# A change to a kernel

A Trainium2 kernel in raw Bass. Each change is traced through the code before it is run; then its result is given, and at the end why.

## The inputs

From the reference program:

~~~python
D_MODEL = 1024
BATCH = 1
SEQ = 128
DEPTH = 2
DEC_BATCH = 1
DEC_SEQ = 512
PAST_LEN = 128
GRID_W = 64
EPS = 1e-6
Q_BLOCK = 128
ROPE_BASE = 10000.0
CHUNK = 128
SG_WIDTH = 512
SG_GROUPS = 8
SG_GROUP_DIM = SG_WIDTH // SG_GROUPS
DIFF_HEADS = 4
DIFF_HEAD_DIM = 64
DIFF_WIDTH = DIFF_HEADS * 2 * DIFF_HEAD_DIM
NA_HEADS = 8
NA_HEAD_DIM = 64
NA_WIDTH = NA_HEADS * NA_HEAD_DIM
NA_WIN_R = 8
NA_WIN_C = 16
FNET_GROUPS = 4
FNET_WIDTH = D_MODEL
FNET_GROUP_DIM = FNET_WIDTH // FNET_GROUPS
N_BRANCH = 4
IN_SIZES = (SG_WIDTH, SG_WIDTH, SG_WIDTH,
            DIFF_WIDTH, DIFF_WIDTH, DIFF_WIDTH, DIFF_WIDTH,
            NA_WIDTH, NA_WIDTH, NA_WIDTH, NA_WIDTH,
            FNET_WIDTH, N_BRANCH * D_MODEL)
IN_WIDTH = sum(IN_SIZES)
IN_SPLITS = tuple(int(v) for v in np.cumsum(IN_SIZES)[:-1])
kernel_name = "hybrid_diffusion_gated_branches_step"
~~~

The reference program's inputs, by name, type and shape:

~~~text
x_prompt: float32 [1, 128, 1024]
x_sample: float32 [1, 512, 1024]
cache_diff_k: float32 [1, 2, 128, 4, 128]
cache_diff_v: float32 [1, 2, 128, 4, 128]
cache_na_k: float32 [1, 2, 128, 8, 64]
cache_na_v: float32 [1, 2, 128, 8, 64]
c: float32 [1, 1024]
c_ctx: float32 [1024]
w_mod: float32 [2, 1024, 3072]
b_mod: float32 [2, 3072]
g_pre: float32 [2, 1024]
g_post: float32 [2, 1024]
w_in: float32 [2, 1024, 10752]
sg_norm_g: float32 [2, 512]
sg_w: float32 [2, 8, 128, 128]
sg_b: float32 [2, 8, 128]
diff_lam_q1: float32 [2, 64]
diff_lam_k1: float32 [2, 64]
diff_lam_q2: float32 [2, 64]
diff_lam_k2: float32 [2, 64]
diff_subln_g: float32 [2, 128]
na_rpb: float32 [2, 8, 15, 31]
w_proj_sg: float32 [2, 512, 1024]
w_proj_diff: float32 [2, 512, 1024]
w_proj_na: float32 [2, 512, 1024]
w_proj_fnet: float32 [2, 1024, 1024]
w_out: float32 [2, 1024, 1024]
~~~

## The kernel

This version passes the check below. Parts that the changes do not touch are left out, as marked.

~~~python
from contextlib import ExitStack
import concourse.bass as bass
from concourse import mybir
F32 = mybir.dt.float32
F32R = mybir.dt.float32r
ALU = mybir.AluOpType
ACT = mybir.ActivationFunctionType
AX_X = mybir.AxisListType.X
P = 128
D_MODEL = 1024
DEPTH = 2
SEQ = 128
DEC = 512
NTOK = DEC + SEQ
TILES = NTOK // P
KT = D_MODEL // P
# ... lines 17 to 19 left out
SLOT = 1024
# ... lines 21 to 26 left out
FOLDED = NYQ + SEQ
# ... lines 28 to 33 left out
NEG = -1.0e30
WIN = 256
SPAN = WIN + P
SHRINK, CLAMP, OVERFLOW = 2.0 ** -8, 2.0 ** 58, 2.0 ** 112
SIGNALS = {
# ... lines 39 to 87 left out
    ("TP", "diff", True): {"atready": 1, "tpready": 1},
    ("PV", "diff", True): {"pvfree": 1, "pvready": 1},
    ("NR", 0): {"chain": 3},
    ("M", 0): {"dready": 1, "free": 1},
    ("NR", 1): {"chain": 3, "epsd": 1, "powd": 1},
# ... lines 93 to 99 stand in the diff
    ("F", "nq"): {"dready": 1, "free": 1},
    ("F", "nk"): {"dready": 1, "free": 1},
    ("S", "na", True, 0): {"expd": 1, "nmax": 1, "sready": 1},
    ("S", "na", False, 0): {"expd": 1, "nmax": 1, "sadd": 1, "sready": 1},
# ... lines 104 to 139 left out
def interleave(units, fillers):
    out, put, at, places = [], 0, 0, units.count(None)
# ... lines 142 to 155 left out
def differential():
    units = [(f, 0, t) for f in range(4) for t in range(TILES)]
    out, late = [], []
    for u, (f, hh, t) in enumerate(units):
# ... lines 160 to 167 left out
        late = []
        if f and t < 3:
            out.append(("NR", "diff", f - 1, t))
        if f and t == 3:
            late = [("YT", "diff", f - 1)]
    u = len(units) - 1
    out += [("TP", "diff", u, *units[u]), ("PV", "diff", u, *units[u])] + late
# ... lines 175 to 196 stand in the diff
    s = []
    dm = iter([("DM", n) for n in range(DEFERRED)] if l == 0 else [])
    some = lambda n: [d for _, d in zip(range(n), dm)]
# ... lines 200 to 209 left out
    rest = interleave(differential(), parts([("F", "dgate", f) for f in range(4)] + branch(0)))
    before = rest.index(("P", 0, 2))
    for n, step in enumerate(rest):
        s.append(step)
# ... lines 214 to 220 stand in the diff
            between += [("F", n, f + 1) for n in ("nq", "nk", "nv")] + [("VT", f + 1)]
        between += [("F", "ngate", f)]
    s += interleave(neighbourhood(), parts(between + branch(1))) + [("VO", "nv"), ("KO",)]
    s += [("FENCE",), ("LFN",), ("MODG",)]
# ... lines 225 to 237 left out
def plan():
# ... lines 239 to 249 left out
    V = lambda *pj: [("T", "sgv", p, j) for p, j in pj]
# ... lines 251 to 309 left out
class Plan:
    def __init__(self):
        self.seq = plan()
        self.steps = [s for _, s in self.seq]
        self.layer = [l for l, _ in self.seq]
        self.at = {(l, s): i for i, (l, s) in enumerate(self.seq)}
# ... lines 316 to 321 left out
        for i, (l, step) in enumerate(self.seq):
# ... lines 323 to 368 left out
        self.unit = {(s[0], s[1], s[2]): s for s in self.steps if s[0] in ("S", "TP", "PV")}
        self.before, total = [], {}
# ... lines 371 to 378 left out
        step = self.steps[i]
# ... lines 380 to 384 left out
    def signals(self, i):
        out = dict(SIGNALS.get(variant(self.steps[i]), {}))
# ... lines 387 to 400 stand in the diff
class Count:
    def __init__(self):
        self.i, self.mine, self.passed = 0, {}, {}
    def at(self, i):
# ... lines 405 to 408 left out
    def before(self, name):
        return PLAN.before[self.i].get(name, 0)
    def step(self, name, step=None, k=None, layer=None):
        layer = PLAN.layer[self.i] if layer is None else layer
        i = self.i if step is None else PLAN.at[layer, step]
        return PLAN.before[i].get(name, 0) + (PLAN.signals(i).get(name, 0) if k is None else k)
# ... lines 415 to 420 left out
def program(nc, A, O):
    with ExitStack() as ctx:
        def sb(name, shape, dt=F32):
            return ctx.enter_context(nc.sbuf_tensor(name, shape, dt))
# ... lines 425 to 438 left out
        whi = sb("whi", [P, SPLITS, SLOT], F32R)
        wlo = sb("wlo", [P, SPLITS, SLOT], F32R)
        z = sb("z", [P, NTOK])
        gate_m = sb("gate_m", [P, 2, NTOK])
# ... lines 443 to 448 stand in the diff
        amul = sb("amul", [P, KT, 2])
        ggate = sb("ggate", [P, KT, 2])
        bmod = sb("bmod", [P, DEPTH, MODS])
        gpre = sb("gpre", [P, DEPTH, KT])
        gpost = sb("gpost", [P, DEPTH, KT])
# ... lines 454 to 480 left out
        QT, KTt, cK, V, cV = (R1[n] for n in ("QT", "KTt", "cK", "V", "cV"))
        tabs, AB, ABn, Vs = (R1[n] for n in ("tabs", "AB", "ABn", "Vs"))
        stage2, lamv, G, Pm, AT, yb, qr, rt = (R2[n] for n in ("stage2", "lamv", "G", "Pm", "AT", "yb", "qr", "rt"))
        ropeC, ropeS, nko, EO, fgate = (R2[n] for n in ("ropeC", "ropeS", "nko", "EO", "fgate"))
        grow, xres, diag, junk = R1["grow"], R2["xres"], R2["diag"], R2["junk"]
# ... lines 486 to 499 left out
        both = diag[:].rearrange("p k c -> p (k c)")
        less, more = both[:, 0:FOLDED], both[:, 512:512 + FOLDED]
        def tab(name, rows=P):
            return tabs[0:rows, TABS[name]]
        def pos(name):
# ... lines 505 to 512 stand in the diff
            return ps[:, 2 * b:2 * b + 2, 0:HALF]
        def dflat(b, n=NTOK):
# ... lines 515 to 526 left out
        def _(sp):
            for j in range(4):
                sp.dma_start(staged(j), A["w_mod"][:, j, :]).then_inc(sems["wm12"], 16)
            for j in range(TILES):
                sp.dma_start(X[:, j, :], A["x_sample"][j * P:(j + 1) * P, :] if j < 4 else A["x_prompt"]).then_inc(sems[f"xload{j}"], 16)
            count = Count()
            def load_entry(e):
# ... lines 534 to 538 left out
                        sp.wait_ge(sems["dmod"], 2 * (n + 1))
                sp.dma_start(raw[:, e % RAWS, :], A["wstream"][e]).then_inc(sems[f"raw{e % RAWS}"], 16)
            for j in range(4, 4 + len(FIRST)):
# ... lines 542 to 548 stand in the diff
                sp.dma_start(dst, src).then_inc(sems["pro"], 16)
            for e in range(RAWS, len(PLAN.stream)):
                load_entry(e)
# ... lines 552 to 554 left out
        def _(pool):
# ... lines 556 to 601 left out
        def _(act_e):
# ... lines 603 to 615 left out
            if True:
# ... lines 617 to 625 left out
                def load(dst, src, name="load"):
                    act_e.dma_start(dst, src).then_inc(sems[name], 16)
# ... lines 628 to 633 left out
                for i, (layer, step) in enumerate(PLAN.seq):
# ... lines 635 to 648 left out
                            act_e.wait_ge(sems["yout"], count.step("yout", ("Yb", j), layer=layer - 1))
# ... lines 650 to 655 left out
                    elif kind == "H":
# ... lines 657 to 660 left out
                        act_e.wait_ge(sems["chain"], count.step("chain", ("MOD",)))
# ... lines 662 to 664 left out
                        for k in range(4):
                            ins = act_e.activation(h3[:, k, :], ps[:, 5 + 2 * j % 3, k * P:(k + 1) * P], ACT.Identity,
                                                   bias=modv[:, k, c:c + 1], scale=amul[:, k, c:c + 1])
# ... lines 668 to 672 left out
                    elif kind == "HK":
# ... lines 674 to 683 left out
                        act_e.activation(hT[:, 0, k, :], h[:, 0:NTOK], ACT.Copy).then_inc(sems["hhi"], 1)
# ... lines 685 to 689 left out
                    elif kind == "LSG":
                        act_e.wait_ge(sems["htp"], count.before("htp"))
                        if layer:
                            act_e.wait_ge(sems["store"], count.before("store"))
# ... lines 694 to 696 left out
                    elif kind == "LAT":
                        load(cK[:], A["cache_dk"][layer])
                        load(cV[:], A["cache_dv"][layer])
                        load(ropeC[:], A["rope_c"])
                        load(ropeS[:], A["rope_s"])
# ... lines 702 to 708 stand in the diff
                        j = step[1]
                        act_e.wait_ge(sems["tready"], count.step("tready", ("T", "sgv", 3, j)) if layer else
                                      count.step("tready", ("TK", KT - 1), j + 1))
                        squares(ps[:, j, :], junk[:, 0:512], ss[:, 1, j:j + 1])
                    elif kind == "QT":
                        dst, j = (QT, KTt)[step[1] == "dk"], step[2]
# ... lines 715 to 721 left out
                    elif kind == "VO":
                        if step[1] == "nv":
                            act_e.wait_ge(sems[PLAN.free(layer, ("VT", 3))], count.step(PLAN.free(layer, ("VT", 3)), ("VT", 3)))
                        load(O["new_diff_v" if step[1] == "dv" else "new_na_v"][layer], V[:, 4, :], "store")
                    elif kind == "KO":
                        act_e.wait_ge(sems["qtready"], count.step("qtready"))
                        act_e.activation(nko[:], ps[:, 6, :], ACT.Copy).then_inc(sems["kout"], 1)
                        act_e.wait_ge(sems["kout"], count.own("kout"))
                        load(O["new_na_k"][layer], nko[:], "store")
                    elif kind == "F":
                        name, f = step[1], step[2]
                        act_e.wait_ge(sems["dready"], count.step("dready"))
                        if name in ("nq", "nk", "nv"):
                            dst = {"nq": QT, "nk": KTt, "nv": G}[name]
                            scale = 0.125 if name == "nq" else 1.0
                            grid = by_columns(dst[:, f, 0:DEC])
# ... lines 738 to 747 left out
                        elif name != "sgu":
                            if name == "sgg":
                                dst = sgate[:, f % 2, :]
                                if f >= 2:
                                    act_e.wait_ge(sems["zfull"], count.step("zfull", ("SG", f - 2)))
                            elif name == "fgate":
                                dst = fgate[:, f % 2, :]
                                if f >= 2:
                                    act_e.wait_ge(sems["zfull"], count.step("zfull", ("FB", f // 2 - 1)))
                            else:
                                dst = G[:, f, :]
                            act_e.activation(halves(dst), dsplit(b), ACT.Tanh, scale=0.5).then_inc(sems["tanhd"], 1)
# ... lines 760 to 766 left out
                    elif kind == "FB":
# ... lines 768 to 770 left out
                            act_e.wait_ge(sems["chain"], count.step("chain", ("FB", g - 1), 2))
                        act_e.activation(Vs[:], ps[:, 2 * b + 1, 0:FOLDED], ACT.Copy).then_inc(sems["vcopied"], 1)
                        act_e.wait_ge(sems["vcopied"], count.own("vcopied"))
                        for half in range(2):
# ... lines 775 to 783 stand in the diff
                        if name == "diff":
                            n = P if t == 4 else NTOK
                            dst, src = Pm[:, slot, 0:n], scores[:, 0:n]
                        else:
                            n = P if t == 4 else SPAN
                            dst, src = near[:, u % 2, 0:n], ps[:, 4 + u % 2, 0:n]
                            if u >= 4:
                                act_e.wait_ge(sems["stat"], count.step("stat", PLAN.unit["PV", name, u - 4]))
                        if u >= 2:
                            act_e.wait_ge(sems["tpready"], count.step("tpready", PLAN.unit["TP", name, u - 2]))
                        act_e.wait_ge(sems["nmax"], count.step("nmax"))
                        act_e.activation(dst, src, ACT.Exp,
                                         bias=nmax[:, slot:slot + 1], accum_out=esum[:, slot:slot + 1]).then_inc(sems["expd"], 1)
                        act_e.wait_ge(sems["expd"], count.own("expd"))
                    elif kind == "TP":
                        _, name, u, f, hh, t = step
                        n = P if t == 4 else NTOK if name == "diff" else SPAN
                        src = turned[:, 0:n] if name == "diff" else ps[:, 6 + u % 2, 0:n]
# ... lines 802 to 808 stand in the diff
                        act_e.wait_ge(sems["dready"], count.step("dready"))
                        if m >= 2:
                            last = ("P", step[1], m - 2)
# ... lines 812 to 817 left out
                    elif kind == "MX":
                        k = step[1]
                        act_e.wait_ge(sems["mixd"], count.step("mixd", ("P", 3, k)))
# ... lines 821 to 823 left out
                    elif kind == "GR":
                        act_e.wait_ge(sems["dready"], count.step("dready"))
                        act_e.activation(grow[:, step[1], :], dflat(PLAN.buf[i], 1024), ACT.Copy).then_inc(sems[f"free{b}"], 1)
                        act_e.wait_ge(sems[f"free{b}"], count.own(f"free{b}"))
                    elif kind == "LEND":
                        names = ("x_sample", "x_prompt") if layer == 0 else ("y_sample", "y_prompt")
                        if layer:
                            act_e.wait_ge(sems["store"], count.step("store", ("Yb", TILES - 1), layer=layer - 1))
                        of = A if layer == 0 else O
# ... lines 833 to 844 left out
                        act_e.wait_ge(sems["yout"], count.step("yout"))
# ... lines 846 to 849 left out
        def _(dve):
# ... lines 851 to 867 left out
            if True:
# ... lines 869 to 873 left out
                for i, (layer, step) in enumerate(PLAN.seq):
# ... lines 875 to 885 left out
                                          ALU.add).then_inc(sems["chain"], 1)
                        dve.wait_ge(sems["chain"], count.own("chain"))
                        dve.scalar_tensor_tensor(amul[:], modv[:, KT:2 * KT, :], 1.0,
                                                 gpre[:, layer, :].unsqueeze(2).to_broadcast([P, KT, 2]), ALU.add, ALU.mult).then_inc(sems["chain"], 1)
                        dve.wait_ge(sems["chain"], count.own("chain"))
# ... lines 891 to 893 left out
                                          bmod[:, layer, 2 * KT:3 * KT].unsqueeze(2).to_broadcast([P, KT, 2]), ALU.add).then_inc(sems["chain"], 1)
                        dve.wait_ge(sems["chain"], count.own("chain"))
                        dve.tensor_tensor(ggate[:], modv[:, 2 * KT:3 * KT, :],
                                          gpost[:, layer, :].unsqueeze(2).to_broadcast([P, KT, 2]), ALU.mult).then_inc(sems["chain"], 1)
                        dve.wait_ge(sems["chain"], count.own("chain"))
# ... lines 899 to 905 left out
                    elif kind == "DK":
# ... lines 907 to 912 left out
                        if k == 0:
                            dve.wait_ge(sems["modready"], 1)
                            dve.tensor_tensor(modv[:, 0:4, :], ps[:, 5, 0:8].rearrange("p (k c) -> p k c", c=2),
                                              bmod[:, 0, 0:4].unsqueeze(2).to_broadcast([P, 4, 2]), ALU.add).then_inc(sems["modk"], 1)
# ... lines 917 to 920 left out
                            dve.wait_ge(sems["modk"], count.own("modk"))
                        dve.scalar_tensor_tensor(amul[:, k, :], mods[:, 0, 2 * (KT + k):2 * (KT + k) + 2], bmod1[:, k:k + 1],
# ... lines 923 to 929 stand in the diff
                                                         1.0, 0.0, ALU.mult, ALU.add, lam[:, l, 2 + n:3 + n]).then_inc(sems["lamdot"], 1)
                                dve.wait_ge(sems["lamdot"], 2 * l + n + 1)
                        dve.wait_ge(sems["lamexp"], 1)
                        for l in range(DEPTH):
                            dve.tensor_tensor(lam[:, l, 6:7], lam[:, l, 1:2], lam[:, l, 0:1], ALU.subtract).then_inc(sems["chain"], 1)
                            dve.wait_ge(sems["chain"], count.own("chain"))
                            dve.tensor_tensor(lam[:, l, 6:7], lam[:, l, 6:7], lam[:, l, 4:5], ALU.subtract).then_inc(sems["chain"], 1)
                            dve.wait_ge(sems["chain"], count.own("chain"))
                            dve.tensor_scalar(subln[:, l:l + 1], subln[:, l:l + 1], lam[:, l, 5:6], 0.5, ALU.mult, ALU.mult).then_inc(sems["chain"], 1)
                            dve.wait_ge(sems["chain"], count.own("chain"))
# ... lines 940 to 971 left out
                        dve.wait_ge(sems["load"], count.step("load", ("LSG",)))
# ... lines 973 to 985 left out
                            dve.wait_ge(sems["load"], count.step("load", ("LAT",)))
# ... lines 987 to 1007 left out
                                                  ropeC[:, j, :].unsqueeze(1).to_broadcast([P, 8, DH]), ALU.mult).then_inc(sems["chain"], 1)
                                dve.wait_ge(sems["chain"], count.own("chain"))
# ... lines 1010 to 1020 left out
                                        ins.then_inc(sems["chain"], 1)
                                        dve.wait_ge(sems["chain"], count.own("chain"))
                                dve.tensor_tensor(qr[:, j, :], rt[:, 0, :], rt[:, 1, :], ALU.add).then_inc(sems["rope"], 1)
                                dve.wait_ge(sems["rope"], count.own("rope"))
                    elif kind == "F":
                        name, f = step[1], step[2]
                        if name in ("dgate", "ngate", "sgg", "fgate"):
                            dst = {"sgg": sgate[:, f % 2, :], "fgate": fgate[:, f % 2, :]}.get(name, G[:, f % 4, :])
# ... lines 1029 to 1032 left out
                        elif name == "sgu":
# ... lines 1034 to 1036 left out
                            dst = halves(sgate[:, f % 2, :])
                            dve.scalar_tensor_tensor(dst, dsplit(b), 0.5, dst, ALU.mult, ALU.mult).then_inc(sems[f"free{b}"], 1)
# ... lines 1039 to 1044 left out
                    elif kind == "SG":
                        f = step[1]
                        dve.wait_ge(sems["dready"], count.step("dready"))
                        dve.tensor_tensor(z[:].rearrange("p (n t) -> p n t", n=TILES),
                                          dflat(b).rearrange("p (n t) -> p n t", n=TILES),
                                          bsb[:, f, :].unsqueeze(1).to_broadcast([P, TILES, P]), ALU.add).then_inc(sems[f"free{b}"], 1)
                        dve.wait_ge(sems[f"free{b}"], count.own(f"free{b}"))
                        last = ("F", "sgu", f)
                        dve.wait_ge(sems[PLAN.free(layer, last)], count.step(PLAN.free(layer, last), last))
                        dve.tensor_tensor(z[:], z[:], sgate[:, f % 2, :], ALU.mult).then_inc(sems["zfull"], 1)
# ... lines 1055 to 1064 stand in the diff
                        if name == "diff":
# ... lines 1066 to 1075 stand in the diff
                        dve.wait_ge(sems["nmax"], count.own("nmax"))
                        if m == 1:
                            n, slot, r = P if t == 4 else NTOK, 2 * u % 4, u % 4 * 2
                            dve.wait_ge(sems["expd"], count.step("expd"))
                            dve.reciprocal(rsum[:, r:r + 2], esum[:, slot:slot + 2]).then_inc(sems["stat"], 1)
                            dve.wait_ge(sems["stat"], count.own("stat"))
                            if True:
                                dve.scalar_tensor_tensor(comb_c[:, 0:1], rsum[:, r + 1:r + 2], lam[:, layer, 6:7],
                                                         esum[:, slot:slot + 1], ALU.mult, ALU.mult).then_inc(sems["chain"], 1)
                                dve.wait_ge(sems["chain"], count.own("chain"))
# ... lines 1086 to 1088 left out
                    elif kind == "PV":
                        _, name, u, f, hh, t = step
                        r = (u % 4) * 2
                        if f >= 2 and t in (0, 4):
                            dve.wait_ge(sems["dready"], count.step("dready", ("YT", name, f - 2)))
                        if name == "na":
                            dve.wait_ge(sems["expd"], count.step("expd", PLAN.unit["S", name, u]))
                            dve.reciprocal(rsum[:, r:r + 1], esum[:, u % 4:u % 4 + 1]).then_inc(sems["stat"], 1)
                            dve.wait_ge(sems["stat"], count.own("stat"))
                        dve.wait_ge(sems["pvready"], count.step("pvready"))
                        if name == "diff":
                            dve.tensor_scalar(yb[:, f % 2, t, :], out_pv, rsum[:, r:r + 1], None, ALU.mult).then_inc(sems["pvfree"], 1)
                            dve.wait_ge(sems["pvfree"], count.own("pvfree"))
                        else:
                            dve.tensor_scalar(yb[:, f % 2, t, hh * 64:hh * 64 + 64], ps[:, 6 + u % 2, SPAN:SPAN + 64],
                                              rsum[:, r:r + 1], 0.5, ALU.mult, ALU.mult).then_inc(sems["pvfree"], 1)
                            dve.wait_ge(sems["pvfree"], count.own("pvfree"))
# ... lines 1106 to 1110 left out
                            dve.tensor_scalar(z3, y3, SHRINK, CLAMP, ALU.mult, ALU.min).then_inc(sems["chain"], 1)
                            dve.wait_ge(sems["chain"], count.own("chain"))
                            dve.tensor_scalar(z3, z3, -CLAMP, None, ALU.max).then_inc(sems["chain"], 1)
                            dve.wait_ge(sems["chain"], count.own("chain"))
                            dve.tensor_tensor(z[:], z[:], z[:], ALU.mult).then_inc(sems["chain"], 1)
                            dve.wait_ge(sems["chain"], count.own("chain"))
                        elif part == 1:
                            dve.tensor_reduce(ss[:, 0, 0:TILES], z3, AX_X, ALU.add).then_inc(sems["chain"], 1)
                            dve.wait_ge(sems["chain"], count.own("chain"))
                            dve.tensor_scalar(finite[:, 0:TILES], ss[:, 0, 0:TILES], OVERFLOW, None, ALU.is_lt).then_inc(sems["chain"], 1)
                            dve.wait_ge(sems["chain"], count.own("chain"))
                            dve.tensor_scalar(ss[:, 0, 0:TILES], ss[:, 0, 0:TILES], OVERFLOW, 1.0 / (SHRINK * SHRINK * P),
                                              ALU.min, ALU.mult).then_inc(sems["chain"], 1)
                            dve.wait_ge(sems["chain"], count.own("chain"))
# ... lines 1125 to 1128 left out
                            dve.tensor_tensor(rstd[:, 0:TILES], rstd[:, 0:TILES], finite[:, 0:TILES], ALU.mult).then_inc(sems["chain"], 1)
                            dve.wait_ge(sems["chain"], count.own("chain"))
# ... lines 1131 to 1141 left out
                                              ALU.mult).then_inc(sems["chain"], 1)
                            dve.wait_ge(sems["chain"], count.own("chain"))
# ... lines 1144 to 1149 left out
                            dve.wait_ge(sems["load"], count.step("load", ("LFN",)))
# ... lines 1151 to 1153 left out
                                              ALU.add).then_inc(sems["chain"], 1)
# ... lines 1155 to 1180 left out
                    elif kind == "FB":
                        g = step[1]
                        dve.wait_ge(sems["vcopied"], count.step("vcopied"))
                        U, row = ps[:, 2 * b, 0:FOLDED], ps[0:1, 4 + g % 2, 0:FOLDED]
# ... lines 1185 to 1247 left out
        def _(pe):
# ... lines 1249 to 1259 left out
            if True:
# ... lines 1261 to 1265 left out
                for i, (layer, step) in enumerate(PLAN.seq):
# ... lines 1267 to 1279 left out
                    if kind == "H":
                        j = step[1]
                        pe.wait_ge(sems["xn"], count.step("xn", ("Xb", j)))
                        for a in range(2):
# ... lines 1284 to 1286 left out
                            for k in range(4):
                                at = (4 * a + k) * P
# ... lines 1289 to 1315 left out
                    elif kind == "T" and len(step) == 4:
                        _, name, part, j = step
# ... lines 1318 to 1354 left out
                    elif kind in ("F", "M", "P", "PART"):
                        whole = step[1] if kind == "PART" else step
                        small = whole[0] == "P" and whole[1] < 3
                        src, base, at, ks = (act if whole[0] == "P" else hT), 0, 0, KT
                        if small:
                            base, at, ks = 4 * (whole[1] % 2), 4 * (whole[2] % 2), 4
# ... lines 1361 to 1374 left out
                    elif kind == "SG":
                        f = step[1]
                        if f == 0:
                            pe.wait_ge(sems["load"], count.step("load", ("LSG",)))
                            pe.wait_ge(sems["tfree"], count.before("tfree"))
# ... lines 1380 to 1385 left out
                    elif kind == "QT":
# ... lines 1387 to 1391 left out
                        if PLAN.before[i].get("qtfree", 0) >= 2:
                            pe.wait_ge(sems["qtfree"], PLAN.before[i]["qtfree"] - (0 if j == 0 else 1))
# ... lines 1394 to 1396 left out
                    elif kind == "KO":
                        pe.wait_ge(sems["atready"], count.before("atready"))
                        pe.wait_ge(sems["pvfree"], count.before("pvfree"))
                        for f in range(4):
                            ins = pe.transpose(ps[:, 6, f * P:(f + 1) * P], KTt[:, f, DEC:NTOK], ident[:])
# ... lines 1402 to 1411 stand in the diff
                            if name == "diff":
                                pe.wait_ge(sems["load"], count.step("load", ("LAT",)))
                            else:
                                pe.wait_ge(sems["bias"], count.step("bias", ("E", 0)))
                        if name == "na" and t == 4 and hh == 0:
                            for last in (("F", "nq", f), ("F", "nk", f)):
                                pe.wait_ge(sems[PLAN.free(layer, last)], count.step(PLAN.free(layer, last), last))
# ... lines 1419 to 1433 stand in the diff
                            pe.matmul(scores[:, 0:DEC], q, KTt[row:row + 64, f, 0:DEC], start=True, stop=True)
                            ins = pe.matmul(scores[:, DEC:NTOK], q, cK[row:row + 64, f, :], start=True, stop=True)
                        ins.then_inc(sems["sready"], 1)
                    elif kind == "TP":
                        _, name, u, f, hh, t = step
                        slot = (2 * u) % 4 if name == "diff" else u % 2
                        if name == "diff":
                            pe.wait_ge(sems["comb"], count.step("comb", ("S", name, u, f, hh, t, 1)))
                        else:
                            pe.wait_ge(sems["expd"], count.step("expd", ("S", name, u, f, hh, t, 0)))
                        if name == "na" and u >= 2:
                            pe.wait_ge(sems["atready"], count.step("atready", PLAN.unit["TP", name, u - 2]))
                            pe.wait_ge(sems["pvfree"], count.step("pvfree", PLAN.unit["PV", name, u - 2]))
                        elif count.before("pvfree"):
                            pe.wait_ge(sems["atready"], count.before("atready"))
                            pe.wait_ge(sems["pvfree"], count.before("pvfree"))
                        dst, src = (turned, Pm[:, slot, :]) if name == "diff" else (ps[:, 6 + u % 2, :], near[:, u % 2, :])
                        for c in range(1 if t == 4 else 5 if name == "diff" else 3):
                            ins = pe.transpose(dst[:, c * P:(c + 1) * P], src[:, c * P:(c + 1) * P], ident[:])
                        ins.then_inc(sems["tpready"], 1)
                    elif kind == "PV":
                        _, name, u, f, hh, t = step
                        wide = P if name == "diff" else 64
                        c0 = f * P + hh * 64
                        pe.wait_ge(sems["atready"], count.step("atready", ("TP", name, u, f, hh, t)))
# ... lines 1459 to 1468 stand in the diff
                        f = step[1]
                        last = ("F", "nv", f)
# ... lines 1471 to 1474 left out
                    elif kind == "YT":
                        f = step[2]
                        if step[1] == "diff":
                            pe.wait_ge(sems["nrm"], count.step("nrm", ("NR", "diff", f, 2)))
                        else:
                            pe.wait_ge(sems["pvfree"], count.before("pvfree"))
                        for t in range(TILES):
                            at = t * P + 64 if step[1] == "na" and t < 4 else t * P
# ... lines 1483 to 1532 left out
def constants(np):
# ... lines 1534 to 1559 left out
                       ("alt", alt[None]), ("pick", np.eye(P, GROUPS)), ("sign", sign)):
        tabs[:, TABS[name]] = part
    _, dc, inside = window(np)
# ... lines 1563 to 1569 stand in the diff
    }
def window(np):
    q, k = np.arange(P), np.arange(WIN)
# ... lines 1573 to 1576 left out
    dc, inside = [], []
# ... lines 1578 to 1617 left out
def kernel(**inputs):
# ... lines 1619 to 1636 left out
    wide = x["w_mod"][0, :, 0:512].reshape(KT, P, 512).transpose(1, 0, 2).reshape(P, 4, SLOT)
# ... lines 1638 to 1649 left out
    dr, dc, _ = window(np)
# ... lines 1651 to 1653 left out
    A = {k: nc.dram_tensor(f"in_{k}", arrays[f"in_{k}"].shape, F32, kind="ExternalInput").ap() for k in a}
    outs = {"y_prompt": (SEQ, D_MODEL), "y_sample": (DEC, D_MODEL), "new_diff_k": (DEPTH, SEQ, 512),
            "new_diff_v": (DEPTH, SEQ, 512), "new_na_k": (DEPTH, SEQ, 512), "new_na_v": (DEPTH, SEQ, 512)}
    O = {k: nc.dram_tensor(f"out_{k}", s, F32, kind="ExternalOutput").ap() for k, s in outs.items()}
# ... lines 1658 to 1663 left out
~~~

## The check

Each version is built for the chip and then run in the instruction-level simulator with its race detector on. The run must end, and the outputs must be finite and agree with the reference within bounds. A version can fail by a data race, a semaphore race, a deadlock, NaN or inf, wrong values, a read of memory that it has not written, or a refusal by the build. The simulator fills memory that was never written with NaN and refuses most reads of bytes that still belong to an earlier tile.

## Change 1, to the kernel above

~~~diff
--- before.py
+++ after.py
@@ -93,7 +93,7 @@
     ("NR", 2): {"chain": 1, "nrm": 5},
     ("P", 0): {"dready": 1, "free": 1},
     ("YT", "diff"): {"acthi": 1, "actlo": 1, "dready": 1, "free": 1},
-    ("LNA",): {"load": 48},
+    ("LNA",): {"load": 32},
     ("F", "nv"): {"dready": 1, "free": 1},
     ("VT",): {"dready": 1, "free": 1},
     ("E",): {"bias": 1, "bload": 16},
@@ -175,22 +175,25 @@
     out += [("NR", "diff", 3, p) for p in range(3)]
     return out + [None] * 3 + [("YT", "diff", 3)]
 def neighbourhood():
-    units = [(f, hh, t) for f in range(4) for hh in range(2) for t in [4, 0, 1, 2, 3]]
+    units = [(f, hh, t) for f in range(4) for t in [4, 0, 1, 2, 3] for hh in range(2)]
+    both = lambda kind, u: [(kind, "na", n, *units[n]) for n in (u, u + 1)]
     out, late = [], []
-    for u, (f, hh, t) in enumerate(units):
-        if t == 4 and 2 * f + hh < 7:
-            out.append(("E", 2 * f + hh + 1))
-        out += [("S", "na", u, f, hh, t, 0), None]
+    for u in range(0, len(units), 2):
+        f, _, t = units[u]
+        if t == 4 and f < 3:
+            out += [("E", 2 * f + 2), ("E", 2 * f + 3)]
+        out += [s + (0,) for s in both("S", u)]
         if u:
-            out.append(("TP", "na", u - 1, *units[u - 1]))
-        if u >= 2:
-            out.append(("PV", "na", u - 2, *units[u - 2]))
-        out += late
+            out += both("TP", u - 2)
+        out.append(None)
+        if u:
+            out += both("PV", u - 2)
+        out += late + [None]
         late = []
-        if u >= 2 and units[u - 2][0] != units[u - 1][0]:
-            late = [("YT", "na", units[u - 2][0])]
-    u = len(units) - 1
-    out += [("TP", "na", u, *units[u]), ("PV", "na", u - 1, *units[u - 1]), None, ("PV", "na", u, *units[u])]
+        if u and units[u - 2][0] != f:
+            late = [("YT", "na", f - 1)]
+    u = len(units) - 2
+    out += both("TP", u) + [None] + both("PV", u)
     return out + [None] * 2 + [("YT", "na", 3)]
 def layer_middle(l):
     T = lambda name: [("T", name, p) for p in range(4)]
@@ -214,7 +217,7 @@
         if step[0] == "S" and n < before:
             s += some(1)
     assert not some(1)
-    s += [("FENCE",), ("LNA",), ("E", 0), ("F", "nq", 0), ("F", "nk", 0), ("F", "nv", 0), ("VT", 0)]
+    s += [("FENCE",), ("LNA",), ("E", 0), ("E", 1), ("F", "nq", 0), ("F", "nk", 0), ("F", "nv", 0), ("VT", 0)]
     between = []
     for f in range(4):
         if f < 3:
@@ -387,14 +390,14 @@
         if "free" in out:
             out[f"free{self.buf[i]}"] = out.pop("free")
         if "bload" in out:
-            out[f"bload{self.steps[i][1] % 2}"] = out.pop("bload")
+            out[f"bload{self.steps[i][1] % 4}"] = out.pop("bload")
         return out
 PLAN = Plan()
 SLOTS = PLAN.slots
 SEMS = ["raw0", "raw1", "hi", "lo", "used", "dready", "free0", "free1", "tready", "tfree", "sready", "sadd", "nmax", "expd",
         "stat", "comb", "tpready", "atready", "pvready", "pvfree", "nrm", "epsd", "powd", "xss", "xn", "zfull", "ysum",
         "acthi", "actlo", "fold", "vcopied", "rope", "qtready", "qtfree", "tanhd", "htp", "hfree", "hhi", "hlo", "dmod",
-        "load", "bload0", "bload1", "store", "bias", "kout", "diag", "yout", "chain", "mixd",
+        "load", "bload0", "bload1", "bload2", "bload3", "store", "bias", "kout", "diag", "yout", "chain", "mixd",
         "first", "crow", "pro", "early", "xload0", "xload1", "xload2", "xload3", "xload4", "setup", "tanhc", "silu", "rows",
         "modk", "moddot", "modrow", "modcopied", "modready", "lamdot", "lamexp", "hfreed"] + [f"wm{n}" for n in range(13)]
 UNFENCED = {"raw0", "raw1", "hi", "lo", "used"}
@@ -443,6 +446,7 @@
         ident = sb("ident", [P, P])
         ones = sb("ones", [P, P])
         subln = sb("subln", [P, DEPTH])
+        colmask = sb("colmask", [P, 64])
         mods = sb("mods", [P, DEPTH, 2 * MODS])
         bmod1 = sb("bmod1", [P, KT])
         modv = sb("modv", [P, MODS, 2])
@@ -505,8 +509,9 @@
             return tab(name).rearrange("p (a c) -> p a c", a=2)
         pflat = Pm[:].rearrange("p a c -> p (a c)")
         near = pflat[:, 0:2 * SPAN].rearrange("p (a c) -> p a c", a=2)
-        ebias = pflat[:, 2 * SPAN:2 * SPAN + 1024].rearrange("p (a c) -> p a c", a=2)
-        wmask = pflat[:, 2 * SPAN + 1024:2 * SPAN + 1536]
+        spill = AT[:].rearrange("p a c -> p (a c)")[:, 768:1280]
+        ebias = [pflat[:, 2 * SPAN + 512 * n:2 * SPAN + 512 * n + 512] for n in range(3)] + [spill]
+        turned_sb = AT[:].rearrange("p a c -> p (a c)")[:, 0:768].rearrange("p (a c) -> p a c", a=2)
         ps = ctx.enter_context(nc.psum_tensor("ps", [P, 8, 512], F32))
         sems = {n: ctx.enter_context(nc.semaphore(n)) for n in SEMS}
         def dsplit(b):
@@ -542,7 +547,7 @@
                 sp.dma_start(staged(j), A["w_mod"][:, j, :]).then_inc(sems[f"wm{j - 4}"], 16)
                 if j in (4, 6):
                     load_entry(j // 2 - 2)
-            for dst, src in ((gpost[:], A["g_post"]),
+            for dst, src in ((gpost[:], A["g_post"]), (colmask[:], A["colmask"]),
                              (subln[:], A["diff_subln_g"]),
                              (lamv[:], A["lam_vecs"].partition_broadcast(P)),
                              (lam[:, :, 4:6], A["lam_init"].partition_broadcast(P))):
@@ -702,7 +707,6 @@
                     elif kind == "LNA":
                         load(cK[:], A["cache_nk"][layer])
                         load(cV[:], A["cache_nv"][layer])
-                        load(wmask, A["colmask"])
                     elif kind == "LFN":
                         load(tabs[:], A["dft"])
                     elif kind == "VS":
@@ -775,9 +779,9 @@
                             act_e.wait_ge(sems["zfull"], count.step("zfull", k=half + 1))
                             operand_hi(2 * g + half, z[:], act)
                     elif kind == "E":
-                        if step[1]:
+                        if step[1] >= 4:
                             act_e.wait_ge(sems["sadd"], count.before("sadd"))
-                        load(ebias[:, step[1] % 2, :], A["rpb"][layer, step[1]], f"bload{step[1] % 2}")
+                        load(ebias[step[1] % 4], A["rpb"][layer, step[1]], f"bload{step[1] % 4}")
                     elif kind == "S":
                         _, name, u, f, hh, t, m = step
                         slot = (2 * u + m) % 4 if name == "diff" else u % 4
@@ -802,7 +806,8 @@
                         if u >= 2:
                             act_e.wait_ge(sems["pvready"], count.step("pvready", PLAN.unit["PV", name, u - 2]))
                         act_e.wait_ge(sems["tpready"], count.step("tpready"))
-                        act_e.activation(AT[:, u % 2, 0:n], src, ACT.Copy).then_inc(sems["atready"], 1)
+                        dst = AT[:, u % 2, 0:n] if name == "diff" else turned_sb[:, u % 2, 0:n]
+                        act_e.activation(dst, src, ACT.Copy).then_inc(sems["atready"], 1)
                         act_e.wait_ge(sems["atready"], count.own("atready"))
                     elif kind == "M":
                         m = step[2]
@@ -923,7 +928,7 @@
                                                  gpre[:, 0, k:k + 1].to_broadcast([P, 2]), ALU.add, ALU.mult).then_inc(sems["modk"], 1)
                         dve.wait_ge(sems["modk"], count.own("modk"))
                     elif kind == "LAM":
-                        dve.wait_ge(sems["pro"], 16 * 4)
+                        dve.wait_ge(sems["pro"], 16 * 5)
                         for l in range(DEPTH):
                             for n in range(2):
                                 dve.tensor_tensor_reduce(lamv[:, l, 2 * n, :], lamv[:, l, 2 * n, :], lamv[:, l, 2 * n + 1, :],
@@ -1055,10 +1060,11 @@
                         dve.wait_ge(sems["zfull"], count.own("zfull"))
                         operand_lo(f, z[:], act)
                     elif kind == "E":
-                        if step[1] == 0:
-                            dve.wait_ge(sems["load"], count.step("load", ("LNA",)))
-                        dve.wait_ge(sems[f"bload{step[1] % 2}"], count.step(f"bload{step[1] % 2}"))
-                        dve.tensor_tensor(ebias[:, step[1] % 2, :], ebias[:, step[1] % 2, :], wmask, ALU.add).then_inc(sems["bias"], 1)
+                        name = f"bload{step[1] % 4}"
+                        dve.wait_ge(sems[name], count.step(name))
+                        grid = ebias[step[1] % 4].rearrange("p (c r a) -> p c r a", c=8, a=8)
+                        dve.tensor_tensor(grid, grid, colmask[:].rearrange("p (c a) -> p c a", c=8).unsqueeze(2).to_broadcast([P, 8, 8, 8]),
+                                          ALU.add).then_inc(sems["bias"], 1)
                         dve.wait_ge(sems["bias"], count.own("bias"))
                     elif kind == "S":
                         _, name, u, f, hh, t, m = step
@@ -1066,10 +1072,10 @@
                             slot, src = (2 * u + m) % 4, scores[:, 0:P if t == 4 else NTOK]
                         else:
                             slot, src = u % 4, ps[:, 4 + u % 2, 0:P if t == 4 else SPAN]
-                        dve.wait_ge(sems["sready"], count.step("sready"))
+                        dve.wait_ge(sems["sready"], count.step("sready", PLAN.unit["S", name, u | 1] if name == "na" else None))
                         if name == "na" and t < 4:
                             o = WIN * (t == 3)
-                            dve.tensor_tensor(src[:, 0:WIN], src[:, 0:WIN], ebias[:, hh, o:o + WIN],
+                            dve.tensor_tensor(src[:, 0:WIN], src[:, 0:WIN], ebias[(2 * f + hh) % 4][:, o:o + WIN],
                                               ALU.add).then_inc(sems["sadd"], 1)
                             dve.wait_ge(sems["sadd"], count.own("sadd"))
                         dve.tensor_reduce(nmax[:, slot:slot + 1], src, AX_X, ALU.max, negate=True).then_inc(sems["nmax"], 1)
@@ -1402,10 +1408,9 @@
                         ins.then_inc(sems["qtready"], 1)
                     elif kind == "S":
                         _, name, u, f, hh, t, m = step
-                        if name == "na" and u >= 2:
-                            pe.wait_ge(sems["expd"], count.step("expd", PLAN.unit["S", name, u - 2]))
-                        else:
-                            pe.wait_ge(sems["expd"], count.before("expd"))
+                        if name == "na" and hh:
+                            continue
+                        pe.wait_ge(sems["expd"], count.before("expd"))
                         if u == 0:
                             pe.wait_ge(sems["tfree"], count.before("tfree"))
                             pe.wait_ge(sems["qtfree"], count.before("qtfree"))
@@ -1419,15 +1424,22 @@
                         row = 64 * (m if name == "diff" else hh)
                         q = QT[row:row + 64, f, t * P:(t + 1) * P]
                         if name == "na":
-                            out = ps[:, 4 + u % 2, :]
-                            keys = KTt[row:row + 64, f, min(t, 2) * P:min(t, 2) * P + WIN]
-                            if t == 3:
-                                keys = KTt[row:row + 64, f, 0:DEC].rearrange("p (b c) -> p b c", b=4)[:, 0:4:3]
-                            if t == 4:
-                                ins = pe.matmul(out[:, 0:P], q, KTt[row:row + 64, f, DEC:NTOK], start=True, stop=True)
-                            else:
-                                pe.matmul(out[:, 0:WIN], q, keys, start=True, stop=True)
-                                ins = pe.matmul(out[:, WIN:SPAN], q, cK[row:row + 64, f, :], start=True, stop=True)
+                            operands = []
+                            for h in range(2):
+                                half = slice(64 * h, 64 * h + 64)
+                                q = QT[half, f, t * P:(t + 1) * P]
+                                keys = KTt[half, f, min(t, 2) * P:min(t, 2) * P + WIN]
+                                if t == 3:
+                                    keys = KTt[half, f, 0:DEC].rearrange("p (b c) -> p b c", b=4)[:, 0:4:3]
+                                operands.append((ps[:, 4 + h, :], q, keys, cK[half, f, :], KTt[half, f, DEC:NTOK]))
+                            if t < 4:
+                                for out, q, keys, _, _ in operands:
+                                    pe.matmul(out[:, 0:WIN], q, keys, start=True, stop=True)
+                            for out, q, _, cached, own in operands:
+                                at = 0 if t == 4 else WIN
+                                ins = pe.matmul(out[:, at:at + P], q, own if t == 4 else cached, start=True, stop=True)
+                                ins.then_inc(sems["sready"], 1)
+                            continue
                         elif t == 4:
                             ins = pe.matmul(scores[:, 0:P], q, KTt[row:row + 64, f, DEC:NTOK], start=True, stop=True)
                         else:
@@ -1459,10 +1471,11 @@
                         if name == "na" and t == 4 and hh == 0:
                             pe.wait_ge(sems[PLAN.free(layer, ("VT", f))], count.step(PLAN.free(layer, ("VT", f)), ("VT", f)))
                         out = out_pv if name == "diff" else ps[:, 6 + u % 2, SPAN:SPAN + 64]
+                        stat = AT[:, u % 2, :] if name == "diff" else turned_sb[:, u % 2, :]
                         of = range(4) if name == "diff" else (0, 3) if t == 3 else (t, t + 1)
                         tiles = [V[:, 4, c0:c0 + wide]] if t == 4 else [V[:, c, c0:c0 + wide] for c in of] + [cV[:, c0:c0 + wide]]
                         for c, v in enumerate(tiles):
-                            ins = pe.matmul(out[:, 0:wide], AT[:, u % 2, c * P:(c + 1) * P], v, start=c == 0,
+                            ins = pe.matmul(out[:, 0:wide], stat[:, c * P:(c + 1) * P], v, start=c == 0,
                                             stop=c == len(tiles) - 1)
                         ins.then_inc(sems["pvready"], 1)
                     elif kind == "VT":
@@ -1563,7 +1576,7 @@
     lam_init = np.array([0.8 - 0.6 * math.exp(-0.3 * n) for n in range(DEPTH)])
     return {
         "ident": np.eye(P, dtype=np.float32),
-        "colmask": np.where(inside, 0.0, NEG).astype(np.float32),
+        "colmask": np.where(inside.reshape(P, 8, 8, 8)[:, :, 0], 0.0, NEG).reshape(P, 64).astype(np.float32),
         "rope_c": tiles(cos), "rope_s": tiles(sin),
         "dft": tabs.astype(np.float32),
         "lam_init": np.stack([lam_init, 1 - lam_init], 1)[None].astype(np.float32),
~~~

### Trace

1. The hunks in order.
 - SIGNALS: `("LNA",)` drops from 48 to 32 on `load`.
 - `neighbourhood()`: units become (f, t, hh), handled in pairs; E entries come two at a time.
 - `layer_middle`: `("E", 1)` follows `("E", 0)`.
 - `bload` indices become modulo 4, with two new semaphores.
 - New SBUF tensor `colmask` [128, 64].
 - `ebias` becomes three slices of `Pm` plus `spill` in `AT`; `turned_sb` is `AT` columns 0 to 767.
 - sp loads `colmask` on `pro`; ACT's LNA loses the `wmask` load.
 - ACT E waits from entry 4 on; ACT TP writes `turned_sb`.
 - DVE LAM waits for 80. DVE E loses its `load` wait and adds a broadcast mask. DVE S waits for the pair's `sready`.
 - PE S issues both heads at hh=0 into banks 4 and 5, and skips hh=1. PE PV reads `turned_sb`.
 - The `colmask` array is shrunk on the host.

2. Layout. SPAN = 256+128 = 384, so `near` takes flat columns 0 to 767 of `Pm`. The three bias slots take 768 to 1279, 1280 to 1791 and 1792 to 2303. The diff code uses slots 0 to 3 of NTOK = 640 in `Pm`, so it has at least 2560 columns. `AT` has slots 0 and 1 of 640, giving 1280 columns: `turned_sb` ends at 768 and `spill` is 768 to 1279. Nothing overlaps.

3. Does a bias load overwrite live data? For f=0, E 2 and E 3 precede the first S and fill slots 2 and 3; they are fresh after `("FENCE",)`, and no na step has used them. For f=1, E 4 and E 5 refill slots 0 and 1 after `act_e.wait_ge(sems["sadd"], count.before("sadd"))`, which covers every S of f=0. For f=2, E 6 and E 7 refill slots 2 and 3, last read at f=1. DVE reads `(2 * f + hh) % 4`, so f=3, hh=1 gives 7 % 4 = 3, which matches. In-flight DMAs never share a `bload` here: bload0 is at 16 and consumed before E 4 takes it to 32.

4. The mask. `pro` now has gpost, colmask, subln, lamv and lam: 5 loads, 80, equal to `16 * 5`. DVE passes that in LAM and reads `colmask` later on its own stream. The view (c a) with `unsqueeze(2)` gives [P,8,1,8], broadcast to [P,8,8,8] against (c r a), 512 elements. The host array is 128 by 64. Whether `inside` is constant over r lies in the omitted lines of `window`; nothing printed contradicts it.

5. Can the pair schedule hang? Iteration u=2 emits S2, S3, TP0, TP1, a gap, PV0, PV1. PE's S2 waits for all earlier `expd` (0 and 1). ACT's exp 2 waits for `tpready` of TP0, which stands later in the list, but PE reaches TP0 right after issuing the S2/S3 matmuls, needing only `expd` of S0. Likewise exp 3 needs TP1. A middle trip, u=20: TP18 needs `atready` of TP16 and `pvfree` of PV16, both from iteration 18. Last trip, u=38: S38, S39, TP36, TP37, PV36, PV37, then TP38, TP39, PV38, PV39. No cycle arises.

6. PSUM and `sready`. PE writes banks 4 and 5 at hh=0 and increments after each head's last matmul, twice in all, matching one signal per S step. DVE waits for `PLAN.unit["S", name, u | 1]`, so it reads neither bank until both are finished. The two row halves write different banks, so different row tiles do not meet in one bank. The next pair waits for all exps before rewriting. Banks 6 and 7 keep their `atready` and `pvfree` waits at distance 2.

7. `AT` readers. ACT TP u writes `turned_sb[:, u%2]` after `pvready` of PV u-2, and PE PV reads it after `atready`. Column limit 384 matches three chunks. The name change is consistent on both sides.

8. The removed wait. The old DVE E 0 ran `dve.wait_ge(sems["load"], count.step("load", ("LNA",)))` before incrementing `bias`. LNA loads `cK`, `cV` and, formerly, the mask. Does anyone else order `cK` and `cV` now? PE at u=0 does `if name == "diff": pe.wait_ge(sems["load"], ... ("LAT",))`, else only `pe.wait_ge(sems["bias"], count.step("bias", ("E", 0)))`. That `bias` increment formerly carried the load wait to PE. Now DVE waits only for `bload0`, then adds and increments.

9. Does the DMA order on ACT's queue supply the edge? ACT issues the `cK` load, the `cV` load, then E 0's load. The Trainium skill's DMA page states that completion is not FIFO per issuing engine: a later k = 1 DMA's semaphore reaching 16 says nothing about an earlier k = 16 DMA's other 15 engines. So whether `bload0` at 16 proves `cK` landed turns on how many engines E 0's load uses.

10. Other routes to PE. The whole S branch on PE is printed: `expd`, `tfree`, `qtfree`, `bias`, and the `free` values of nq and nk. The printed ACT waits on that path include `dready`, `tpready`, `nmax` and `stat`; the DVE ones include `bload`, `sready`, `expd` and `pvready`. None is on `load`. The fence stands before LNA; the next stands after the attention. Some ACT F lines and the VT transfer are omitted, but the old code needed no `load` wait there.

11. First access. u=0 and 1 have t=4 and use `KTt` and `V[:, 4]` only. At u=2, t=0, PE runs `pe.matmul(out[:, WIN:SPAN], q, cached, ...)` with `cached = cK[half, f, :]`, while the printed lines show no wait on `load` for LNA's DMA write of `cK`. PV at u=2 reads `cV[:, c0:c0 + wide]`. Both were written earlier by LAT, so the bytes are not unwritten: the defect would be an unordered write and read.

12. Weighing. Layout, bias rotation, pairing, counts and mask shape hold on the printed lines. With the dropped `load` wait, no printed wait on `load` stands between the ACT-queue DMAs of `cK` and `cV` and PE, which likely leaves them unordered. The race detector is expected to report this at the first na score matmul with cached keys in layer 0, before any output is compared.

Verdict before the run: it fails with a data race (chance of passing: 6 in 100).

### Result

The version deadlocked.

~~~text
DeadlockException: Deadlock detected!
simulate(): machine quiescent with 7 timeline(s) still parked — deadlock:
  Core 0: ACT waits for PE, PE waits for ACT.
  Core 0: ACT is stuck at I-2300 (EventSemaphore, just before kernel.py:799): tpready (Sem116) is 21 and must be >= 22. PE I-11411 (Matmult, kernel.py:1464) would add 1, but comes 1 instruction after I-11410, where PE is stuck; 98 more instructions would add to it.
  Core 0: PE is stuck at I-11410 (EventSemaphore, just before kernel.py:1464): atready (Sem117) is 20 and must be >= 21. ACT I-2304 (Activation, kernel.py:810) would add 1, but comes 3 instructions after I-2300, where ACT is stuck; 99 more instructions would add to it.
  Core 0: SP is stuck at I-241 (DMACopy, kernel.py:545): lo (Sem103) is 48 and must be >= 49. PL I-866 (TensorTensor, kernel.py:567) would add 1, but PL is stuck at it; 175 more instructions would add to it.
  Core 0: PL is stuck at I-866 (TensorTensor, kernel.py:567): hi (Sem102) is 48 and must be >= 49. ACT I-2311 (Activation, kernel.py:629) would add 1, but comes 7 instructions after I-2300, where ACT is stuck; 175 more instructions would add to it.
  Core 0: DVE is stuck at I-6030 (TensorScalarPtr, kernel.py:1109): pvready (Sem118) is 20 and must be >= 21. PE I-11452 (Matmult, kernel.py:1478) would add 1, but comes 40 instructions after I-11410, where PE is stuck; 99 more instructions would add to it.
~~~

## Why change 1 failed

Another version passed the same check. Against the failing version:

~~~diff
--- before.py
+++ after.py
@@ -1457,8 +1457,9 @@
                             pe.wait_ge(sems["atready"], count.step("atready", PLAN.unit["TP", name, u - 2]))
                             pe.wait_ge(sems["pvfree"], count.step("pvfree", PLAN.unit["PV", name, u - 2]))
                         elif count.before("pvfree"):
-                            pe.wait_ge(sems["atready"], count.before("atready"))
-                            pe.wait_ge(sems["pvfree"], count.before("pvfree"))
+                            of = step if name == "diff" else PLAN.unit["TP", name, 0]
+                            pe.wait_ge(sems["atready"], count.step("atready", of, 0))
+                            pe.wait_ge(sems["pvfree"], count.step("pvfree", of, 0))
                         dst, src = (turned, Pm[:, slot, :]) if name == "diff" else (ps[:, 6 + u % 2, :], near[:, u % 2, :])
                         for c in range(1 if t == 4 else 5 if name == "diff" else 3):
                             ins = pe.transpose(dst[:, c * P:(c + 1) * P], src[:, c * P:(c + 1) * P], ident[:])
~~~

The message reports a cycle at the second na transpose of layer 0. The differential part has 4·5 = 20 units, so `atready` and `tpready` stand at 20 when it ends.

The new `neighbourhood()` emits S2, S3, TP0, TP1. PE's TP0 raises `tpready` to 21. PE's TP1 has u=1, so it misses the branch `if name == "na" and u >= 2` and takes `elif count.before("pvfree")`. There `pe.wait_ge(sems["atready"], count.before("atready"))` now counts TP0's copy: 20+1 = 21, at I-11410.

ACT does that copy (I-2304) only after S3. S3 waits for `tpready` of `PLAN.unit["TP", name, u - 2]`, which is TP1: 22, at I-2300. Each waits for the other; DVE, SP and PL wait behind them.

In the original order, TP0 stood before S2 on ACT and TP1 before S3, so the same wait was met.

The repair sets `of` to na unit 0 and takes `count.step("atready", of, 0)`, which is 20; the `pvfree` target is unchanged at 20. This cures the cycle: the wait still covers the differential users, and TP1 writes bank 7 while TP0's result lies in bank 6. For diff the value is unchanged.

A chip would hang too (not run): the cycle is in the code's own semaphore waits, and the overview page has each engine run its own stream, synchronised by semaphores.

The trace in hindsight. Step 5 went wrong. It said PE reaches TP0 "needing only `expd` of S0" and "Likewise exp 3 needs TP1", without listing TP1's own waits. TP0 and TP1 both take the `elif` branch; for TP1, `count.before("atready")` is 21, owed by an ACT step behind S3. The middle trip, u=20, used the u-2 branch and could not show this. Step 6 repeated the slip: banks 6 and 7 keep waits "at distance 2" only from u=2. Step 5's "No cycle arises" and step 12's claim that the pairing holds are therefore false as well.

Steps 8 to 12 forecast a report at the first cached-key matmul. PE had already issued the matmuls of u=2, which stand before TP0, and no race was reported. The passing version leaves the removed `load` wait out as well, so that was not the fault the check saw. The DMA page still says a later k = 1 DMA's semaphore does not prove an earlier k = 16 DMA landed on its other 15 engines. No simulator pass settles whether `cK` and `cV` are ordered on a chip (not run), and the printed lines show no wait on `load` in that path.

To carry over. When steps are regrouped so that two producers run before their consumers, evaluate every `count.before(...)` target for the second member of the first pair, in the branch it really takes, and check that the engine owing that count does not first need this step.
